# A change to a kernel

A Trainium2 kernel in raw Bass. Each change is traced through the code before it is run; then its result is given, and at the end why.

## The inputs

From the reference program:

~~~python
D_MODEL = 1024
BATCH = 1
SEQ = 256
DEPTH = 2
GRID_W = 64
CTX_LEN = 256
HEAD_DIM = 64
MIX_WIDTH = D_MODEL
A_HEADS = MIX_WIDTH // (2 * HEAD_DIM)
A_WIDTH = A_HEADS * HEAD_DIM
DECAY_LORA = 64
ICLR_LORA = 64
GATE_LORA = 128
B_HEADS = MIX_WIDTH // (2 * HEAD_DIM)
B_KV_HEADS = 2
WINDOW = 128
BLOCK = 128
C_HEADS = MIX_WIDTH // (2 * HEAD_DIM)
NA_KH = 8
NA_KW = 16
NA_QC = 16
NA_KC = 32
D_HEADS = MIX_WIDTH // (2 * HEAD_DIM)
D_KV_HEADS = 2
D_FF = 4 * D_MODEL
ROPE_BASE = 10000.0
NORM_EPS = 1e-6
GN_EPS = 64e-5
NEG_INF = -1e30
ATTN_SCALE = HEAD_DIM ** -0.5
N_EVEN = (DEPTH + 1) // 2
N_ODD = DEPTH // 2
A_IN = 3 * A_WIDTH + 2 * DECAY_LORA + 2 * ICLR_LORA + GATE_LORA
B_IN = (B_HEADS + 2 * B_KV_HEADS) * HEAD_DIM
C_IN = 3 * C_HEADS * HEAD_DIM
D_IN = (D_HEADS + 2 * D_KV_HEADS) * HEAD_DIM
EVEN_IN = A_IN + B_IN
ODD_IN = C_IN + D_IN
DEPTH_2 = 1
NSA_HEADS = 8
NSA_KV_GROUPS = 2
NSA_GROUP = NSA_HEADS // NSA_KV_GROUPS
NSA_HEAD_DIM = 64
ROPE_THETA = 500000.0
def setup_inputs(seed=0):
    out = dict(first_inputs(seed))
    for name, value in second_inputs(seed + 1).items():
        if name != "x":
            out[name + "_2"] = value
    return out
def setup_inputs(seed=0):
    import zlib
    import numpy as np
    out = dict(_drawn_inputs(seed))
    spreads = {}
    factors = {'a_w2': 8.0,
     'a_a0': 4.377,
     'a_gn_w': 3.195,
     'a_gn_b': 6.48,
     'b_sink': 8.0,
     'd_q_gain': 8.0,
     'd_k_gain': 8.0,
     'norm_mix_w_2': 4.207,
     'cmp_pe_k_2': 64.0,
     'cmp_pe_v_2': 64.0,
     'ret_gn_w_2': 8.0,
     'norm_ffn_w_2': 13.117,
     'ffn_conv_b_2': 26.881,
     'norm_final_w_2': 7.788,
     'c_rpb': 3.006}
    for name, (base, spread) in spreads.items():
        noise = np.random.default_rng([zlib.crc32(name.encode()), seed]).standard_normal(out[name].shape)
        drawn = base * np.exp(spread * noise) if base else spread * noise
        out[name] = jnp.asarray(drawn.astype(out[name].dtype))
    for name, factor in factors.items():
        out[name] = (out[name] * factor).astype(out[name].dtype)
    return out
~~~

## The kernel

This version passes the check below. Parts that the changes do not touch are left out, as marked.

~~~python
def program(nc, I, C, out):
    import math
# ... lines 3 to 33 stand in the diff
    ENG = [PE, VE, SC, GP]
    def done():
        return [q.last() for q in ENG if q.last() is not None]
    def barrier():
        t = done()
        for q in ENG:
            q.owed = [x for x in t if x[0] is not q] + q.owed
    n_sem = [0]
    def new_sem():
        n_sem[0] += 1
        return ctx.enter_context(nc.semaphore(f"s_d{n_sem[0]}"))
    def load(q, pairs, after=()):
        s = new_sem()
        for i, (dst, src) in enumerate(pairs):
            q.add(lambda e, dst=dst, src=src: e.dma_start(dst, src).then_inc(s, 16) and None,
                  after if i == 0 else (), compute=False)
        return ("dma", s, 16 * len(pairs))
    top = [0]
    def sb(*shape):
        n = 1
        for x in shape:
            n *= x
        a = arena[:, top[0]:top[0] + n]
        top[0] += n
        assert top[0] <= AREA, top[0]
        if len(shape) == 2:
            a = a.rearrange("p (a b) -> p a b", a=shape[0])
# ... lines 61 to 66 stand in the diff
        return idle.pop(0)
    def give(b, *t):
        idle.append((b, t))
    def mm(o, l, r, start=True, stop=True, after=(), skip=False):
        return PE.add(lambda e: e.matmul(o, l, r, start=start, stop=stop, skip_group_check=skip), after)
    def tr(o, i, idn, after=()):
        return PE.add(lambda e: e.transpose(o, i, idn), after)
    def act(o, i, f, after=(), **k):
        return SC.add(lambda e: e.activation(o, i, f, **k), after)
    def tt(o, a, b, op, after=(), q=VE):
        return q.add(lambda e: e.tensor_tensor(o, a, b, op), after)
# ... lines 78 to 81 left out
    def stt(o, a, s, b, op0, op1, after=(), q=VE):
        return q.add(lambda e: e.scalar_tensor_tensor(out=o, in0=a, scalar=s, in1=b, op0=op0, op1=op1), after)
    def cp(o, i, after=(), q=VE):
        if q is SC:
            return act(o, i, ACT.Copy, after)
        return q.add(lambda e: e.tensor_copy(o, i), after)
    def recip(o, i, after=()):
        return VE.add(lambda e: e.reciprocal(o, i), after)
    def rmax(o, i, after=()):
        return VE.add(lambda e: e.tensor_reduce(o, i, AX.X, MAX), after)
    def zero(o, after=(), q=GP, v=0.0):
        return q.add(lambda e: e.memset(o, v), after)
    flip = [0]
# ... lines 95 to 118 stand in the diff
    ring_at = [0]
    live = list(range(NSLOT))
    class Slot:
        pass
    def wload(parts):
        s = live[ring_at[0] % len(live)]
        ring_at[0] += 1
        for i, (dst, src) in enumerate(parts(RING[s])):
            SP.add(lambda e, dst=dst, src=src, s=s: e.dma_start(dst, src).then_inc(ring_sem[s], 16) and None,
# ... lines 128 to 141 stand in the diff
        def parts(r):
            v = r[:, 0:nk * tot].rearrange("p (k f) -> p k f", k=nk)
            at, res = 0, []
            for c0, n in pieces:
                res.append((v[:, :, at:at + n], W[0:nk * 128, c0:c0 + n].rearrange("(k p) f -> p k f", p=128)))
# ... lines 147 to 167 stand in the diff
        return load(SC, [(H[:, 0:2, :], I["x"][0].rearrange("(t p) d -> p t d", p=128)),
                         (H[:, 2:4, :], I["ctx"][0].rearrange("(t p) d -> p t d", p=128))], after)
    t_h = load_h()
    mark = top[0]
    VR = [sb(128) for _ in range(4)]
    place, row, pairs = {}, 0, []
    def vec(name, ap):
        nonlocal row
        n = ap.shape[0]
        place[name] = (row, n)
# ... lines 178 to 203 left out
        place[g] = (row, 1)
# ... lines 205 to 209 left out
    b, free = take()
    for i in range(4):
        n = min(128, row - i * 128)
        t = tr(b[:, i * 128:i * 128 + n], VR[i][0:n, :], ident[0:n, 0:n], [t_v, t_id, *free] if i == 0 else ())
    t = cp(VC[:, 0:row], b[:, 0:row], [t])
    give(b, t)
    def col(name, j=0, n=1):
        r = place[name][0]
        return VC[:, r + j:r + j + n]
    t = act(SV[:, :, 0], col("c", 0, 8), ACT.Silu, [t, zero(SV)])
    t_sv = act(SV[:, :, 1], col("c_ctx", 0, 8), ACT.Silu)
    barrier()
# ... lines 222 to 228 stand in the diff
                t = mm(b[q:q + 32, 0:256], SV[:, k, :], w.v[:, k, :], k < 4, k >= 4, [w.tok, t_sv, *free] if k == 0 else ())
            wfree(w, t)
            r = arow[s % 2]
            t = cp(r, b[:, 0:256], [t, arow_free[s % 2]], SC)
            give(b, t)
            b, free = take()
            for f in range(2):
                t = mm(b[:, 2 * f:2 * f + 2], r[:, f * 128:f * 128 + 128], sel, after=[t, t_id, *free])
            arow_free[s % 2] = t
            bias = col("b_ada" + str(i), 2 * s, 2).unsqueeze(2).to_broadcast([128, 2, 2])
            t = tt(MOD[i][:, 2 * s:2 * s + 2, :], b[:, 0:4].rearrange("p (a s) -> p a s", s=2), bias, ADD, [t])
# ... lines 240 to 250 left out
    def spread(vecs, dst, after=()):
        for half in range(2):
# ... lines 253 to 259 left out
    def gate_rows(i, g, part, d, streams):
        t = tt(DER[:, d, :, :], MOD[i][:, part * 8:part * 8 + 8, :],
               col(g + str(i), 0, 8).unsqueeze(2).to_broadcast([128, 8, 2]), MUL, done())
        for s in range(streams):
            spread(lambda k: DER[:, d, k, s:s + 1], GB[:, s, :], [t])
        return [SC.last(), VE.last()]
    def rstd_of(x, n, eps, k, junk, after=()):
        a, b_ = tiny[:, 4 * k:4 * k + 1], tiny[:, 4 * k + 1:4 * k + 2]
        t = act(junk, x, ACT.Square, after, accum_out=a)
        t = ts(b_, a, 1.0 / n, eps, MUL, ADD, [t])
        t = act(b_, b_, ACT.Sqrt, [t])
        return recip(tiny[:, 4 * k + 2:4 * k + 3], b_, [t]), tiny[:, 4 * k + 2:4 * k + 3]
    def turn(src, ntok, dst, gain=None, shift=None, after=(), nf=8):
        for k in range(ntok):
            for q in range(0, nf, 4):
                b, free = take()
# ... lines 276 to 288 stand in the diff
                        t1 = act(o, i, ACT.Identity, [t], scale=g, bias=shift(q + j, s) if shift else 0.0)
                    elif shift:
                        t1 = ts(o, i, g, shift(q + j, s), MUL, ADD, [t])
# ... lines 292 to 297 stand in the diff
        xn, junk = sb(ntok, 1024), sb(1024)
# ... lines 299 to 322 stand in the diff
        m = top[0]
        junk = sb(1024)
        for k in range(ntok):
            t, r = rstd_of(O[:, k, :], 1024, 1e-6, k, junk, after if k == 0 else ())
            t = stt(O[:, k, :], O[:, k, :], r, GB[:, 0 if k < 2 else 1, :], MUL, MUL, [t])
            t = tt(H[:, k, :], H[:, k, :], O[:, k, :], ADD, [t])
        top[0] = m
        return t
    def ffn(i, ntok):
        n = ntok * 128
# ... lines 333 to 363 stand in the diff
        ready, obank = {}, [None]
        def first(i):
            it = items[i]
            n = it["n"]
            b, free = take()
            for x, (l, r, c0, c1) in enumerate(it["mms"]):
                t = mm(b[:, c0:c1], l, r, x == 0, x == len(it["mms"]) - 1,
                       [*free, *(after if i == 0 else ())] if x == 0 else ())
            s = st[:, i % NP, :]
            p = P[i % NP][:, 0:n]
# ... lines 374 to 391 left out
        def second(i):
# ... lines 393 to 398 left out
            nk = len(it["kts"])
# ... lines 400 to 403 left out
        def third(i):
# ... lines 405 to 414 left out
            if it["close"] is not None:
                tv = cp(it["close"], b[:, 0:256], [t])
# ... lines 417 to 425 left out
        top[0] = m
    def rotate(x, n, R, cos, sin, tmp, after, outs=None):
        b, free = take()
        t = mm(b[:, 0:n], R, x, after=[*after, *free])
        t1 = tt(tmp, b[:, 0:n], sin, MUL, [t])
        give(b, t1)
        tt(x, x, cos, MUL)
        for i, o in enumerate(outs or ()):
            s = slice(64 * i, 64 * i + 64)
            t = tt(o[s], x[s], tmp[s], ADD)
        return t if outs else tt(x, x, tmp, ADD)
    def head_sums(x, sq, n, after, scale=None):
        k = {} if scale is None else {"scale": scale}
        t = act(sq, x, ACT.Square, after, **k)
        b, free = take()
        t = mm(b[:, 0:n], bones, sq, after=[t, *free])
        return b, t
    stores = []
    run(modulation(0, 0, 8))
# ... lines 445 to 456 stand in the diff
    t_z = zero(qZ, done())
    t_c = load(SC, [(Rx, C["Rax"]), (cosx, C["cosax"]), (sinx, C["sinax"]), (wmask, C["wmask"]),
                    (snk[0:1, :], I["b_sink"])], done())
    tt(mu0, col("a_mu_prev", 0, 15), col("a_mu_next", 0, 15), ADD)
    ts(mu0, mu0, -1.0, 1.0, MUL, ADD)
    W = I["w_in_even"][0]
    first_w = done()
# ... lines 464 to 470 stand in the diff
        i = b[:, :].rearrange("p (s t) -> p s t", s=2)
        t = act(pA[:, j, :], b[:, :], ACT.Identity, [t], scale=mu0[:, j:j + 1])
        stt(o[:, :, 1:256], i[:, :, 0:255], col("a_mu_prev", j), o[:, :, 1:256], MUL, ADD, [t])
        t = stt(o[:, :, 0:255], i[:, :, 1:256], col("a_mu_next", j), o[:, :, 0:255], MUL, ADD)
        give(b, t)
# ... lines 476 to 482 stand in the diff
        for i in range(2):
            s = slice(64 * i, 64 * i + 64)
            t = ts(qZ[s, 2 * j + i, 256:512], b[s, 256:512], 0.125, None, MUL)
# ... lines 486 to 501 stand in the diff
    t = zero(one, (), VE, 1.0)
    t = mm(b[:, 0:8], one[0:1, :], snk[0:1, :], after=[t, t_c, *free])
    snkb = sb(8)
    t = cp(snkb, b[:, 0:8], [t])
    give(b, t)
    m = top[0]
    tmp = sb(256)
    t = [t_c, *done()]
    for j in range(4):
        rotate(qB[:, j, :], 256, Rx, cosx, sinx, tmp, t, [qZ[:, 2 * j + i, 0:256] for i in range(2)])
# ... lines 512 to 516 left out
    for pair in range(4):
# ... lines 518 to 526 left out
        for h in (2 * pair, 2 * pair + 1):
            po, g = 64 * (h % 2), h // 4
            for qt in range(2):
                q = qZ[:, h, 256 + qt * 128:256 + qt * 128 + 128]
                items.append(dict(
                    n=256, mms=[(q, kB[:, g, 256:512], 0, 256)],
                    sink=snkb[:, h:h + 1], po=po, oc=qt * 128, begin=True, end=True,
                    kts=[(k * 128, 128, vB[:, 2 + k, g * 64:g * 64 + 64]) for k in range(2)],
                    open=h % 2 == 0 and qt == 0, close=OT[:, 4 + pair, 256:512] if h % 2 and qt else None))
    attend(items, done())
    barrier()
    top[0] = m_b
# ... lines 539 to 545 stand in the diff
            n *= x
        for i, (a0, a1) in enumerate(spare):
            if a1 - a0 >= n:
                spare[i] = (a0 + n, a1)
                keep, top[0] = top[0], a0
                r = sb(*shape)
                top[0] = keep
                return r
        return sb(*shape)
    sets = []
    for _ in range(4):
        z = Slot()
        z.P, z.Q, z.T, z.TT, z.LT, z.LK, z.MB, z.MK = [sp(NCH, 128) for _ in range(8)]
        zero(z.P, done())
        z.free = [zero(z.Q)]
# ... lines 561 to 582 left out
        b, free = take()
# ... lines 584 to 590 left out
        b, free = take()
# ... lines 592 to 601 left out
    def unit(z, p, d, half, prepared):
        c0 = half * NCH
        w0, w1 = c0 * 64, c0 * 64 + 256
        arv = ar[d].rearrange("p a (c t) -> p c a t", t=64)[:, c0:c0 + NCH]
        bev, kav, vv = (a[:, c0:c0 + NCH, :] for a in (c8(be[d]), c8(ka[d]), Vbd))
        for h0, h1 in HV:
            cp(z.P[h0:h1, :, h0:h1], bev[h0:h1], [*z.free, *prepared], SC)
            cp(z.Q[h0:h1, :, h0:h1], kav[h0:h1], [*z.free, *prepared], GP)
        dep = [SC.last(), GP.last(), *prepared, *z.free]
# ... lines 611 to 619 left out
        b, free = take()
# ... lines 621 to 642 left out
        b, t1 = product(at_(z.LK), at_(vv), [t])
        t1 = cp(z.Q, v4(b), [t1], SC)
# ... lines 645 to 670 left out
        for h0, h1 in HV:
# ... lines 672 to 674 left out
        z.free = done()
# ... lines 676 to 723 left out
        b, free = take()
# ... lines 725 to 730 left out
    def chain(p, finished, pn):
        dep = finished
        yacc, tmp = OT[:, p, :], pA[:, p, :]
        z = [FF[d][:, order[d][0], :] for d in range(2)]
        for i in range(1, 8):
# ... lines 736 to 752 left out
            z, dep = zn, [tz]
            yield
        chains.pop(0)
        b, free = take()
# ... lines 757 to 769 left out
        b, free = take()
# ... lines 771 to 775 left out
    for p in range(4):
# ... lines 777 to 781 left out
        chains.append(p)
        pending = [chain(p, done(), PN)]
    run(*pending)
# ... lines 785 to 802 stand in the diff
    bias = sb(2, 8, 256)
    rp = I["c_rpb"]
    pairs = []
    for qt in range(2):
        for rq in range(2):
            for h in range(8):
                src = bass.AP(tensor=rp.tensor, offset=rp.offset + (h * 15 + 7 - (2 * qt + rq)) * 31 + 15 - 63,
                              ap=[[1, 64], [31, 4], [1, 64]])
# ... lines 811 to 816 stand in the diff
    W = I["w_in_odd"][0]
    first_w = done()
# ... lines 819 to 825 stand in the diff
            s = slice(64 * i, 64 * i + 64)
            t = ts(qC[s, 2 * j + i, :], b[s, 0:256], 0.125, None, MUL, None, [t, t_z])
        give(b, t)
# ... lines 829 to 835 stand in the diff
        give(b, t)
# ... lines 837 to 866 stand in the diff
    tmp, sq = sb(512), sb(512)
    qg = sb(1)
    ts(qg, col("d_q_gain"), 0.125, None, MUL)
    for x, n, g, o in [(qD[:, j, :], 256, qg, [qZ[:, 2 * j, :], qZ[:, 2 * j + 1, :]]) for j in range(4)] + \
            [(kD[:, j, :], 512, col("d_k_gain"), None) for j in range(2)]:
        b, t = head_sums(x, sq[:, 0:n], n, done())
        t = ts(tmp[:, 0:n], b[:, 0:n], 1.0 / 64, 1e-6, MUL, ADD, [t])
        give(b, t)
        t = act(tmp[:, 0:n], tmp[:, 0:n], ACT.Sqrt, [t])
        recip(tmp[:, 0:n], tmp[:, 0:n], [t])
# ... lines 877 to 879 left out
    top[0] = m
    items = []
    for kind in "CD":
        for pair in range(4):
            for h in (2 * pair, 2 * pair + 1):
                po, g = 64 * (h % 2), h // 4
                for qt in range(2):
                    s = slice(qt * 128, qt * 128 + 128)
# ... lines 888 to 890 left out
                    else:
                        mms = [(qZ[:, h, s], kD[:, g, :], 0, 512)]
                        kts = [(k * 128, 128, vD[:, k, g * 64:g * 64 + 64]) for k in range(4)]
                    dst = OT[:, (0 if kind == "C" else 4) + pair, :]
                    items.append(dict(n=512, mms=mms, po=po, oc=qt * 128, begin=True, end=True, kts=kts,
# ... lines 896 to 904 stand in the diff
    ffn(1, 2)
    norm_turn(2, lambda f, s: col("norm_mix_w_2", f), None)
    W = I["w_in_2"][0]
    Z = sb(2, 1024)
    ga = sb(2, 2048)
    m_n = top[0]
    first_w = done()
# ... lines 912 to 922 stand in the diff
                    (w2k[:, :, 0:64], I["cmp_w2_k_2"][0].rearrange("(t p) d -> p t d", p=128)),
                    (w2k[:, :, 64:128], I["cmp_w2_k_2"][0].rearrange("(t p) d -> p t d", p=128)),
                    (w2v, I["cmp_w2_v_2"][0].rearrange("(t p) d -> p t d", p=128))], done())
    q, qZ = sb(4, 256), sb(8, 256)
    t_z = zero(qZ, done())
# ... lines 928 to 934 stand in the diff
        give(b, t)
    kv = {}
    for nm, c0 in (("kc", 512), ("vc", 640), ("ks", 768), ("kw", 1024)):
# ... lines 938 to 961 stand in the diff
            [(kv[n_][:, g, :], None) for n_ in ("ks", "kw") for g in range(2)]:
        rotate(x, 256, Rn, cosn, sinn, tmp, t, o)
        t = [VE.last()]
# ... lines 965 to 967 left out
    for nm, pe, w1 in (("kc", "cmp_pe_k_2", "cmp_w1_k_2"), ("vc", "cmp_pe_v_2", "cmp_w1_v_2")):
        dep = done()
        for h in range(2):
            v = kv[nm][:, h, :].rearrange("p (c s) -> p s c", s=16)
            for par in range(2):
                s = slice(par * 64, par * 64 + 64)
                for e_ in range(2):
                    tt(blk[s, e_ * 8:e_ * 8 + 8, h, :], v[s, par::2, e_:e_ + 15],
# ... lines 976 to 982 stand in the diff
            wfree(w, t)
        t = act(hid[0:30, :], b[0:30, 0:256], ACT.Gelu_apprx_tanh, [t])
        give(b, t)
        b, free = take()
        for k in range(2):
            t = tr(b[:, k * 32:k * 32 + 30], hid[0:30, k * 128:k * 128 + 128], ident[0:30, 0:30], [t, *free])
        t = cp(hidT, b[:, 0:64].rearrange("p (k c) -> p k c", k=2)[:, :, 0:30], [t])
        give(b, t)
        b, free = take()
# ... lines 992 to 1002 left out
    for pair in range(4):
        for h in (2 * pair, 2 * pair + 1):
            po, g = 64 * (h % 2), h // 4
            for qt in range(2):
                s = slice(qt * 128, qt * 128 + 128)
# ... lines 1008 to 1010 left out
                items.append({**base, "n": 15, "mms": [(ql, kcT[:, g * 15:g * 15 + 15], 0, 15), (ident, cm[:, qt, 0:15], 0, 15)],
                              "m01": c01[:, qt, 0:15], "gate": gt[:, qt, 3 * h:3 * h + 1], "kts": [(0, 15, vcm[0:15, g, :])],
                              "begin": True, "open": h % 2 == 0 and qt == 0})
                for bi, (kn, vo) in enumerate((("ks", 0), ("kw", 128))):
                    items.append({**base, "n": n, "mms": [(ql, kv[kn][:, g, 0:n], 0, n), (ident, caus, n - 128, n)],
                                  "gate": gt[:, qt, 3 * h + 1 + bi:3 * h + 2 + bi],
# ... lines 1017 to 1031 stand in the diff
                z = Z[:, m_, c * 256:c * 256 + 256]
                if add:
                    t1 = tt(g, bs[m_][0][:, 0:256], g, MUL, [t])
                    tt(z, z, g, ADD)
# ... lines 1036 to 1042 stand in the diff
    dec = sb(4, 384)
    gw = sb(1024)
    t_c = load(SC, [(Rr, C["Rret"]), (cosr, C["cosret"]), (sinr, C["sinret"]), (dec, C["dec"])], done())
    spread(lambda k: col("ret_gn_w_2", k), gw, done())
    qr, kr, vr, gr = sb(4, 256), sb(4, 256), sb(2, 1024), sb(2, 1024)
    for dst, c0, sc in ((qr, 1304, 1.0), (kr, 1816, 128 ** -0.5)):
# ... lines 1049 to 1055 stand in the diff
            give(b, t)
    for dst, c0, f in ((vr, 2328, ACT.Copy), (gr, 3352, ACT.Silu)):
# ... lines 1058 to 1064 stand in the diff
    tmp = sb(256)
    t = [t_c, *done()]
    for x in [qr[:, j, :] for j in range(4)] + [kr[:, j, :] for j in range(4)]:
        rotate(x, 256, Rr, cosr, sinr, tmp, t)
        t = [VE.last()]
    ST = [sb(384) for _ in range(2)]
    oR, junk = sb(2, 1024), sb(256)
    st_free = [(), ()]
    for h in range(4):
        s = ST[h % 2]
        b, free = take()
# ... lines 1076 to 1079 left out
        for i in range(2):
# ... lines 1081 to 1089 left out
            k0 = 4 * (2 * h + i)
            a0, a1, a2 = [tiny[:, k0 + x:k0 + x + 1] for x in range(3)]
            t1 = act(o, b[:, 0:256], ACT.Copy, [t1], accum_out=a0)
            give(b, t1)
            ts(a0, a0, -1.0 / 256, None, MUL, None, [t1])
            t1 = ts(o, o, a0, None, ADD)
            t1 = act(junk, o, ACT.Square, [t1], accum_out=a1)
            t1 = ts(a1, a1, 1.0 / 256, 1e-6, MUL, ADD, [t1])
            t1 = act(a1, a1, ACT.Sqrt, [t1])
# ... lines 1099 to 1108 stand in the diff
        for m_ in range(2):
            b, t = tm(w, 0, 256, zT, m_, r)
            t1 = tt(H[:, m_, c * 256:c * 256 + 256], H[:, m_, c * 256:c * 256 + 256], b[:, 0:256], ADD, [t])
            give(b, t1)
        wfree(w, t)
# ... lines 1114 to 1128 stand in the diff
        t = act(u, b[:, 0:256], ACT.Identity, [t, *u_free[j % 3]], scale=col("ffn_conv_w_2", 88 + j), bias=col("ffn_conv_b_2", j))
        stt(u[:, 1:256], b[:, 0:255], col("ffn_conv_w_2", 44 + j), u[:, 1:256], MUL, ADD, [t])
# ... lines 1131 to 1143 stand in the diff
        t = tt(H[:, k, :], H[:, k, :], O[:, k, :], ADD, done())
# ... lines 1145 to 1170 stand in the diff
    block.scalar(lambda e: emit(SC, e))
    block.gpsimd(lambda e: emit(GP, e))
    block.vector(lambda e: emit(VE, e))
    block.tensor(lambda e: emit(PE, e))
    ctx.close()
def tables():
    import numpy as np
    f = np.float32
# ... lines 1179 to 1224 left out
    for l in range(6):
        s_ = 1 << l
# ... lines 1227 to 1247 left out
def kernel(**inputs):
# ... lines 1249 to 1253 left out
    arrays, I, C = {}, {}, {}
    for name in _INS:
        a = np.ascontiguousarray(inputs[name])
        arrays["in_" + name] = a
        I[name] = nc.dram_tensor("in_" + name, a.shape, mybir.dt.float32, kind="ExternalInput").ap()
    for name, a in tables().items():
        arrays["t_" + name] = a
        C[name] = nc.dram_tensor("t_" + name, a.shape, mybir.dt.float32, kind="ExternalInput").ap()
# ... lines 1262 to 1265 left out
~~~

## The check

Each version is built for the chip and then run in the instruction-level simulator with its race detector on. The run must end, and the outputs must be finite and agree with the reference within bounds. A version can fail by a data race, a semaphore race, a deadlock, NaN or inf, wrong values, a read of memory that it has not written, or a refusal by the build. The simulator fills memory that was never written with NaN and refuses most reads of bytes that still belong to an earlier tile.

## Change 1, to the kernel above

~~~diff
--- before.py
+++ after.py
@@ -3,31 +3,42 @@
     import concourse.bass as bass
     from concourse import mybir
     from contextlib import ExitStack
-    F32 = mybir.dt.float32
+    F32, F32R = mybir.dt.float32, mybir.dt.float32r
     ALU = mybir.AluOpType
     ACT = mybir.ActivationFunctionType
     AX = mybir.AxisListType
     MUL, ADD, SUB, MAX = ALU.mult, ALU.add, ALU.subtract, ALU.max
     ctx = ExitStack()
     AREA = 53200
+    WIN = []
+    with ExitStack() as under:
+        for i in range(AREA // 2048):
+            WIN.append(under.enter_context(nc.sbuf_tensor(f"window{i}", [128, 2048], F32R)))
     arena = ctx.enter_context(nc.sbuf_tensor("arena", [128, AREA], F32))
     banks = [ctx.enter_context(nc.psum_tensor(f"bank{i}", [128, 512], F32)) for i in range(8)]
+    class Op:
+        def __init__(self, fn, waits, compute):
+            self.fn, self.waits, self.compute, self.marked, self.value = fn, waits, compute, False, 0
     class Queue:
         def __init__(self, name, chain):
             self.name, self.chain, self.ops, self.tail, self.owed = name, chain, [], None, []
             self.sem = ctx.enter_context(nc.semaphore("s_" + name))
-        def add(self, fn, after=(), compute=True):
-            waits = [t for t in after if t is not None] + self.owed
-            self.owed = []
-            if self.chain and compute and self.tail is not None:
-                waits.append((self, self.tail))
+        def add(self, fn, after=(), compute=True, place=None):
+            waits = [t for t in after if t is not None]
+            if place is None:
+                waits += self.owed
+                self.owed = []
             for t in waits:
                 if t[0] != "dma":
-                    t[0].ops[t[1]][2] = True
-            self.ops.append([fn, waits, False])
-            if compute:
-                self.tail = len(self.ops) - 1
-            return (self, len(self.ops) - 1)
+                    t[1].marked = True
+            op = Op(fn, waits, compute)
+            if place is None:
+                self.ops.append(op)
+            else:
+                self.ops.insert(self.ops.index(place) + 1, op)
+            if compute and (place is None or place is self.tail):
+                self.tail = op
+            return (self, op)
         def last(self):
             return None if self.tail is None else (self, self.tail)
     PE, VE, SC, GP, SP = Queue("pe", False), Queue("ve", True), Queue("sc", True), Queue("gp", True), Queue("sp", False)
@@ -61,6 +72,22 @@
         elif len(shape) == 3:
             a = a.rearrange("p (a b c) -> p a b c", a=shape[0], b=shape[1])
         return a
+    def sb_aligned(*shape):
+        top[0] = (top[0] + 2047) // 2048 * 2048
+        return sb(*shape)
+    def rr(a, dt=None):
+        c = a.offset % AREA
+        span = sum((n - 1) * step for step, n in list(a.ap)[1:])
+        assert c // 2048 == (c + span) // 2048 < len(WIN), (c, span)
+        w = WIN[c // 2048][:, :]
+        if dt is not None:
+            w = w.bitcast(dt)
+        ap = [list(x) for x in a.ap]
+        ap[0][0] = w.ap[0][0]
+        return bass.AP(tensor=w.tensor, offset=(a.offset // AREA) * 2048 + c % 2048, ap=ap)
+    class Pair:
+        def __init__(self, hi, lo):
+            self.hi, self.lo = hi, lo
     idle = [(b, ()) for b in banks]
     def take():
         assert idle, "no bank"
@@ -95,24 +122,30 @@
     def ev(o, i, after=()):
         flip[0] ^= 1
         return cp(o, i, after, SC if flip[0] else VE)
+    def split(raw, hi, lo, after, q=None):
+        t = act(rr(hi), raw, ACT.Copy, after)
+        return tt(rr(lo), raw, rr(hi, F32), SUB, [t], q=q or VE)
+    xt_at = top[0]
+    XT, XH = sb(8, 512), sb(8, 512)
+    X = Pair(XH, XT)
+    NSLOT = 4
+    RING = [sb(2048) for _ in range(NSLOT)]
+    ring_top = top[0]
+    HIGH = [sb(2048) for _ in range(3)]
+    high_top = top[0]
     h_at = top[0]
     H = sb(4, 1024)
-    xt_at = top[0]
-    XT = sb(8, 512)
+    gb_at = top[0]
+    GB = sb(2, 1024)
     VC = sb(512)
     MOD = [sb(48, 2), sb(48, 2)]
     DER = sb(4, 8, 2)
-    gb_at = top[0]
-    GB = sb(2, 1024)
     SV = sb(8, 32)
     arow, arow_free = [sb(256), sb(256)], [None, None]
     sel = sb(2)
     tiny = sb(64)
     ident = sb(128)
     bones = sb(128)
-    NSLOT = 4
-    RING = [sb(2048) for _ in range(NSLOT)]
-    ring_top = top[0]
     ring_sem = [new_sem() for _ in range(NSLOT)]
     ring_n = [0] * NSLOT
     ring_free = [()] * NSLOT
@@ -128,14 +161,33 @@
                    ring_free[s] if i == 0 else (), compute=False)
             ring_n[s] += 16
         w = Slot()
-        w.i, w.ap, w.tok = s, RING[s], ("dma", ring_sem[s], ring_n[s])
+        w.i, w.ap, w.tok, w.high = s, RING[s], ("dma", ring_sem[s], ring_n[s]), None
         return w
     def wfree(w, t):
         ring_free[w.i] = (t,)
-    def cols(W, c0, n, k0=0, nk=8):
+        if w.high is not None:
+            high_free[w.high] = (t,)
+    high_free, high_at = [()] * 3, [0]
+    early = [None]
+    def part_ways(w, n):
+        i = high_at[0] % 3
+        high_at[0] += 1
+        raw, hi = w.ap[:, 0:n], HIGH[i][:, 0:n]
+        sc, ve = early[0] or (None, None)
+        t = SC.add(lambda e: e.activation(rr(hi), raw, ACT.Copy), [w.tok, *high_free[i]], place=sc)
+        t = VE.add(lambda e: e.tensor_tensor(rr(raw), raw, rr(hi, F32), SUB), [t], place=ve)
+        early[0] = (SC.ops[-1], VE.ops[-1])
+        w.high, w.tok = i, t
+        return hi
+    def cols(W, c0, n, k0=0, nk=8, whole=False):
         src = W[k0 * 128:(k0 + nk) * 128, c0:c0 + n].rearrange("(k p) f -> p k f", p=128)
         w = wload(lambda r: [(r[:, 0:nk * n].rearrange("p (k f) -> p k f", k=nk), src)])
         w.v = w.ap[:, 0:nk * n].rearrange("p (k f) -> p k f", k=nk)
+        if whole:
+            early[0] = (SC.ops[-1], VE.ops[-1]) if VE.ops else None
+        else:
+            w.v = Pair(part_ways(w, nk * n).rearrange("p (k f) -> p k f", k=nk), w.v)
+        w.nk = nk
         return w
     def cols_of(W, pieces, nk=8):
         tot = sum(n for _, n in pieces)
@@ -147,21 +199,34 @@
                 at += n
             return res
         w = wload(parts)
-        w.v = w.ap[:, 0:nk * tot].rearrange("p (k f) -> p k f", k=nk)
+        v = w.ap[:, 0:nk * tot].rearrange("p (k f) -> p k f", k=nk)
+        w.v = Pair(part_ways(w, nk * tot).rearrange("p (k f) -> p k f", k=nk), v)
+        w.nk = nk
         return w
-    def fm(w, f0, xT, n, after=()):
-        b, free = take()
-        nk = w.v.shape[1]
-        for k in range(nk):
-            t = mm(b[:, 0:n], w.v[:, k, f0:f0 + 128], xT[:, k, 0:n], k == 0, k == nk - 1,
-                   [w.tok, *free, *after] if k == 0 else ())
+    def mm3(o, l, r, start, stop, after=()):
+        mm(o, rr(l[0]), rr(r[0]), start, False, after)
+        mm(o, rr(l[0]), rr(r[1]), False, False)
+        return mm(o, rr(l[1]), rr(r[0]), False, stop)
+    def fm(w, f0, x, n, after=()):
+        b, free = take()
+        for k in range(w.nk):
+            t = mm3(b[:, 0:n], [a[:, k, f0:f0 + 128] for a in (w.v.hi, w.v.lo)], [a[:, k, 0:n] for a in (x.hi, x.lo)],
+                    k == 0, k == w.nk - 1, [w.tok, *free, *after] if k == 0 else ())
         return b, t
-    def tm(w, f0, nf, xT, tok, after=()):
-        b, free = take()
-        nk = w.v.shape[1]
-        for k in range(nk):
-            t = mm(b[:, 0:nf], xT[:, k, tok * 128:tok * 128 + 128], w.v[:, k, f0:f0 + nf], k == 0, k == nk - 1,
-                   [w.tok, *free, *after] if k == 0 else ())
+    def tm(w, f0, nf, x, tok, after=()):
+        b, free = take()
+        s = slice(tok * 128, tok * 128 + 128)
+        for k in range(w.nk):
+            t = mm3(b[:, 0:nf], [a[:, k, s] for a in (x.hi, x.lo)], [a[:, k, f0:f0 + nf] for a in (w.v.hi, w.v.lo)],
+                    k == 0, k == w.nk - 1, [w.tok, *free, *after] if k == 0 else ())
+        return b, t
+    def by_tokens(w, f0, x, ntok, tmp):
+        b, t = fm(w, f0, x, ntok * 128)
+        t = cp(tmp[:, 0:ntok * 128], b[:, 0:ntok * 128], [t], SC)
+        give(b, t)
+        b, free = take()
+        for k in range(ntok):
+            t = tr(b[:, k * 128:k * 128 + 128], tmp[:, k * 128:k * 128 + 128], ident, [t, *free] if k == 0 else ())
         return b, t
     t_id = load(SC, [(ident, C["ident"]), (bones, C["bones"]), (sel, C["sel"])])
     def load_h(after=()):
@@ -222,7 +287,7 @@
     top[0] = mark
     def modulation(i, f0=0, f1=24):
         for s in range(f0, f1):
-            w = cols(I["w_ada"][i], s * 256, 256)
+            w = cols(I["w_ada"][i], s * 256, 256, whole=True)
             b, free = take()
             for k in range(8):
                 q = 32 * (k % 4)
@@ -276,13 +341,13 @@
                 for j in range(4):
                     t = tr(b[:, j * 128:j * 128 + 128], src[:, k, (q + j) * 128:(q + j) * 128 + 128], ident,
                            [*after, *free] if j == 0 else ())
+                hi, lo = [a[:, q:q + 4, k * 128:k * 128 + 128] for a in (dst.hi, dst.lo)]
                 if gain is None:
-                    tv = ev(dst[:, q:q + 4, k * 128:k * 128 + 128],
-                            b[:, :].rearrange("p (a c) -> p a c", a=4), [t])
+                    tv = split(b[:, :].rearrange("p (a c) -> p a c", a=4), hi, lo, [t])
                     give(b, tv)
                     continue
                 for j in range(4):
-                    o, i = dst[:, q + j, k * 128:k * 128 + 128], b[:, j * 128:j * 128 + 128]
+                    o, i = dst.lo[:, q + j, k * 128:k * 128 + 128], b[:, j * 128:j * 128 + 128]
                     s = 0 if k < 2 else 1
                     g = gain(q + j, s)
                     if q:
@@ -292,6 +357,7 @@
                     else:
                         t1 = ts(o, i, g, None, MUL, None, [t])
                 give(b, t1)
+                split(lo, hi, lo, [t1])
         return [SC.last(), VE.last()]
     def norm_turn(ntok, gain, shift, after=()):
         m = top[0]
@@ -299,24 +365,28 @@
         for k in range(ntok):
             t, r = rstd_of(H[:, k, :], 1024, 1e-6, k, junk, [*after, *done()] if k == 0 else ())
             t = ts(xn[:, k, :], H[:, k, :], r, None, MUL, None, [t])
-        r = turn(xn, ntok, XT, gain, shift, [t, *done()])
+        r = turn(xn, ntok, X, gain, shift, [t, *done()])
         barrier()
         top[0] = m
         return r
-    def out_proj(parts, xT, ntok, O, after):
+    def out_proj(parts, x, ntok, O, after, ready=None, add=False):
         for c in range(4):
             bs = [take() for _ in range(ntok)]
-            for pi, (W, k0, nk) in enumerate(parts):
+            at, tot = 0, sum(p[2] for p in parts)
+            for W, k0, nk in parts:
                 w = cols(W, c * 256, 256, k0, nk)
                 for k in range(nk):
                     for m_ in range(ntok):
                         b, free = bs[m_]
-                        t = mm(b[:, 0:256], xT[:, k0 + k, m_ * 128:m_ * 128 + 128], w.v[:, k, :],
-                               pi == 0 and k == 0, pi == len(parts) - 1 and k == nk - 1,
-                               [w.tok, *free, *after] if k == 0 else ())
+                        s = slice(m_ * 128, m_ * 128 + 128)
+                        dep = [w.tok, *free, *after] if k == 0 else []
+                        t = mm3(b[:, 0:256], [a[:, at, s] for a in (x.hi, x.lo)], [a[:, k, :] for a in (w.v.hi, w.v.lo)],
+                                at == 0, at == tot - 1, dep + (ready[at] if ready and c == 0 else []))
+                    at += 1
                 wfree(w, t)
             for m_ in range(ntok):
-                te = ev(O[:, m_, c * 256:c * 256 + 256], bs[m_][0][:, 0:256], [t])
+                o, i = O[:, m_, c * 256:c * 256 + 256], bs[m_][0][:, 0:256]
+                te = tt(o, o, i, ADD, [t]) if add else ev(o, i, [t])
                 give(bs[m_][0], te)
         return [SC.last(), VE.last()]
     def add_normed(O, ntok, after):
@@ -333,31 +403,34 @@
         gains(i, "g_pre_ff", 4, 1)
         norm_turn(ntok, lambda f, s: DER[:, 1, f, s:s + 1], lambda f, s: MOD[i][:, 24 + f, s:s + 1])
         m = top[0]
-        h1 = sb(32, n)
-        for s in range(16):
-            w = cols(I["w_ff1"][i], s * 256, 256)
-            for f in range(2):
-                b, t = fm(w, f * 128, XT, n, done() if s == 0 and f == 0 else ())
-                j = 2 * s + f
-                if j % 2:
-                    t1 = act(h1[:, j, :], b[:, 0:n], ACT.Relu, [t])
-                    tt(h1[:, j, :], h1[:, j, :], h1[:, j, :], MUL, [t1], q=GP)
-                else:
-                    t1 = act(h1[:, j, :], b[:, 0:n], ACT.Relu, [t])
-                    tt(h1[:, j, :], h1[:, j, :], h1[:, j, :], MUL, [t1])
-                give(b, t1)
-            wfree(w, t)
-        gate_rows(i, "g_post_ff", 5, 3, 1 if ntok == 2 else 2)
+        nt = 8192 // n
+        h1 = Pair(sb_aligned(nt, n), sb_aligned(nt, n))
         O = sb(ntok, 1024)
         W = I["w_ff2"][i]
-        r = out_proj([(W, 0, 8), (W, 8, 8), (W, 16, 8), (W, 24, 8)], h1, ntok, O, [VE.last(), GP.last()])
+        for part in range(32 // nt):
+            ready = []
+            for j in range(nt):
+                if j % 2 == 0:
+                    w = cols(I["w_ff1"][i], (part * nt + j) * 128, 256)
+                b, t = fm(w, (j % 2) * 128, X, n, done() if j == 0 else ())
+                if j % 2:
+                    wfree(w, t)
+                raw, hi = h1.lo[:, j, :], h1.hi[:, j, :]
+                t1 = act(raw, b[:, 0:n], ACT.Relu, [t])
+                give(b, t1)
+                t1 = tt(raw, raw, raw, MUL, [t1], q=GP)
+                ready.append([split(raw, hi, raw, [t1])])
+            parts = [(W, part * nt + k, 8) for k in range(0, nt, 8)]
+            if part == 32 // nt - 1:
+                gate_rows(i, "g_post_ff", 5, 3, 1 if ntok == 2 else 2)
+            r = out_proj(parts, h1, ntok, O, (), ready, part > 0)
         add_normed(O, ntok, r)
         barrier()
         top[0] = m
     def attend(items, after):
         m = top[0]
         NP, NT = 4, 3
-        P = [sb(512) for _ in range(NP)]
+        P = [GB.rearrange("p a b -> p (a b)")[:, i * 512:i * 512 + 512] for i in range(NP)]
         PT = [sb(512) for _ in range(NT)]
         st = sb(NP, 8)
         p_free, pt_free = [()] * NP, [()] * NT
@@ -445,12 +518,14 @@
     gains(0, "g_pre_mix", 1, 0)
     norm_turn(4, lambda f, s: DER[:, 0, f, s:s + 1], lambda f, s: MOD[0][:, f, s:s + 1], [t_h])
     m_layer = top[0]
-    OT = sb(8, 512)
+    OT = sb_aligned(8, 512)
+    m_out = top[0]
     pA = sb(15, 512)
     m_b = top[0]
     qB, qZ = sb(4, 256), sb(8, 512)
     kB = sb(2, 512)
     vB = sb(4, 128)
+    PT0 = GB[:, 0, 0:512]
     Rx, cosx, sinx, wmask = sb(128), sb(256), sb(256), sb(2, 256)
     snk = sb(8)
     mu0 = sb(15)
@@ -464,7 +539,7 @@
     for j in range(15):
         if j % 2 == 0:
             w = cols(W, j * 128, min(256, 1920 - j * 128))
-        b, t = fm(w, (j % 2) * 128, XT, 512, first_w if j == 0 else ())
+        b, t = fm(w, (j % 2) * 128, X, 512, first_w if j == 0 else ())
         if j % 2 or j == 14:
             wfree(w, t)
         o = pA[:, j, :].rearrange("p (s t) -> p s t", s=2)
@@ -476,7 +551,7 @@
     for j in range(4):
         if j % 2 == 0:
             w = cols(W, 1920 + j * 128, 256)
-        b, t = fm(w, (j % 2) * 128, XT, 512)
+        b, t = fm(w, (j % 2) * 128, X, 512)
         if j % 2:
             wfree(w, t)
         t = ts(qB[:, j, :], b[:, 0:256], 0.125, None, MUL, None, [t, t_z])
@@ -486,16 +561,15 @@
         give(b, t)
     w = cols_of(W, [(2432, 64), (2432, 64), (2496, 64), (2496, 64)])
     for g in range(2):
-        b, t = fm(w, g * 128, XT, 512)
+        b, t = fm(w, g * 128, X, 512)
         t1 = ev(kB[:, g, :], b[:, :], [t])
         give(b, t1)
     wfree(w, t)
     w = cols(W, 2560, 128)
-    for k in range(4):
-        b, t = tm(w, 0, 128, XT, k)
-        t1 = ev(vB[:, k, :], b[:, 0:128], [t])
-        give(b, t1)
+    b, t = by_tokens(w, 0, X, 4, PT0)
     wfree(w, t)
+    t1 = ev(vB, b[:, :].rearrange("p (k f) -> p k f", k=4), [t])
+    give(b, t1)
     b, free = take()
     zero(tiny[0:1, 63:64], done(), VE)
     one = sb(128)
@@ -539,7 +613,7 @@
     CH0 = math.exp(-0.5)
     NCH = 4
     del live[2:]
-    spare = [(xt_at, xt_at + 4096), (gb_at, gb_at + 2048), (h_at, h_at + 4096), (ring_top - 4096, ring_top)]
+    spare = [(xt_at, xt_at + 8192), (ring_top - 4096, high_top), (h_at, h_at + 4096), (gb_at, gb_at + 2048)]
     def sp(*shape):
         n = 1
         for x in shape:
@@ -785,18 +859,25 @@
     barrier()
     live.extend((2, 3))
     ring_free[2] = ring_free[3] = tuple(done())
+    high_free[:] = [tuple(done())] * 3
+    early[0] = None
     t_h = load_h(done())
-    top[0] = m_layer + 8 * 512
+    top[0] = m_out
+    OP = Pair(sb_aligned(8, 512), OT)
+    early[0] = (SC.ops[-1], VE.ops[-1])
+    for k in range(8):
+        split(OT[:, k, :], OP.hi[:, k, :], OT[:, k, :], done() if k == 0 else ())
+    r = done()
     gate_rows(0, "g_post_mix", 2, 2, 2)
     O = sb(4, 1024)
-    r = out_proj([(I["w_out"][0], 0, 8)], OT, 4, O, done())
+    r = out_proj([(I["w_out"][0], 0, 8)], OP, 4, O, r)
     add_normed(O, 4, [*r, t_h])
     barrier()
     top[0] = m_layer
     ffn(0, 4)
     gains(1, "g_pre_mix", 1, 0)
     norm_turn(4, lambda f, s: DER[:, 0, f, s:s + 1], lambda f, s: MOD[1][:, f, s:s + 1])
-    OT = sb(8, 256)
+    OT = sb_aligned(8, 256)
     m_c = top[0]
     Rx, cosx, sinx, cmask, flipm = sb(128), sb(256), sb(256), sb(256), sb(128)
     t_c = load(SC, [(Rx, C["Rax"]), (cosx, C["cosax"]), (sinx, C["sinax"]), (cmask, C["cmask"]), (flipm, C["flip"])], done())
@@ -811,6 +892,7 @@
                 pairs.append((bias[rq * 64:rq * 64 + 64, qt, h, :].rearrange("p (a b) -> p a b", a=4), src))
     t_b = load(SC, pairs)
     qC, kC, vC = sb(8, 256), sb(4, 512), sb(4, 512)
+    PT0 = GB[:, 0, 0:512]
     qD, qZ, kD, vD = sb(4, 256), sb(8, 256), sb(2, 512), sb(4, 128)
     zero(qC, done())
     t_z = zero(qZ)
@@ -819,7 +901,7 @@
     for j in range(4):
         if j % 2 == 0:
             w = cols(W, j * 128, 256)
-        b, t = fm(w, (j % 2) * 128, XT, 256, first_w if j == 0 else ())
+        b, t = fm(w, (j % 2) * 128, X, 256, first_w if j == 0 else ())
         if j % 2:
             wfree(w, t)
         for i in range(2):
@@ -829,7 +911,7 @@
     for j in range(4):
         if j % 2 == 0:
             w = cols(W, 512 + j * 128, 256)
-        b, t = fm(w, (j % 2) * 128, XT, 512)
+        b, t = fm(w, (j % 2) * 128, X, 512)
         if j % 2:
             wfree(w, t)
         t = ev(kC[:, j, :], b[:, :], [t])
@@ -837,30 +919,29 @@
     for j in range(2):
         w = cols(W, 1024 + j * 256, 256)
         for k in range(4):
-            b, t = tm(w, 0, 256, XT, k)
+            b, t = tm(w, 0, 256, X, k)
             t1 = ev(vC[:, k, j * 256:j * 256 + 256], b[:, 0:256], [t])
             give(b, t1)
         wfree(w, t)
     for j in range(4):
         if j % 2 == 0:
             w = cols(W, 1536 + j * 128, 256)
-        b, t = fm(w, (j % 2) * 128, XT, 256)
+        b, t = fm(w, (j % 2) * 128, X, 256)
         if j % 2:
             wfree(w, t)
         t = ev(qD[:, j, :], b[:, 0:256], [t])
         give(b, t)
     w = cols_of(W, [(2048, 64), (2048, 64), (2112, 64), (2112, 64)])
     for g in range(2):
-        b, t = fm(w, g * 128, XT, 512)
+        b, t = fm(w, g * 128, X, 512)
         t1 = ev(kD[:, g, :], b[:, :], [t])
         give(b, t1)
     wfree(w, t)
     w = cols(W, 2176, 128)
-    for k in range(4):
-        b, t = tm(w, 0, 128, XT, k)
-        t1 = ev(vD[:, k, :], b[:, 0:128], [t])
-        give(b, t1)
+    b, t = by_tokens(w, 0, X, 4, PT0)
     wfree(w, t)
+    t1 = ev(vD, b[:, :].rearrange("p (k f) -> p k f", k=4), [t])
+    give(b, t1)
     for qt in range(2):
         tt(bias[:, qt, :, :], bias[:, qt, :, :], cmask.unsqueeze(1).to_broadcast([128, 8, 256]), ADD, [t_c, t_b], q=GP)
     m = top[0]
@@ -896,9 +977,13 @@
                                       open=h % 2 == 0 and qt == 0, close=dst if h % 2 and qt else None))
     attend(items, done())
     top[0] = m_c
+    OP = Pair(sb_aligned(8, 256), OT)
+    for k in range(0, 8, 2):
+        split(OT[:, k:k + 2, :], OP.hi[:, k:k + 2, :], OT[:, k:k + 2, :], done() if k == 0 else ())
+    r = done()
     gate_rows(1, "g_post_mix", 2, 2, 1)
     O = sb(2, 1024)
-    r = out_proj([(I["w_out"][1], 0, 8)], OT, 2, O, done())
+    r = out_proj([(I["w_out"][1], 0, 8)], OP, 2, O, r)
     add_normed(O, 2, r)
     barrier()
     top[0] = m_layer
@@ -912,11 +997,11 @@
     for j in range(8):
         w = cols(W, 4376 + j * 256, 256)
         for k in range(2):
-            b, t = tm(w, 0, 256, XT, k, first_w if j == 0 else ())
+            b, t = tm(w, 0, 256, X, k, first_w if j == 0 else ())
             t1 = act(ga[:, k, j * 256:j * 256 + 256], b[:, 0:256], ACT.Sigmoid, [t])
             give(b, t1)
         wfree(w, t)
-    oN = sb(4, 256)
+    oN, oNh = sb_aligned(4, 256), sb(4, 256)
     Rn, cosn, sinn, caus, cm, c01 = sb(128), sb(256), sb(256), sb(128), sb(2, 16), sb(2, 16)
     w2k, w2v = sb(2, 128), sb(2, 64)
     t_c = load(SC, [(Rn, C["Rnsa"]), (cosn, C["cosnsa"]), (sinn, C["sinnsa"]), (caus, C["caus"]), (cm, C["cmpm"]), (c01, C["cmp01"]),
@@ -928,7 +1013,7 @@
     for j in range(4):
         if j % 2 == 0:
             w = cols(W, j * 128, 256)
-        b, t = fm(w, (j % 2) * 128, XT, 256)
+        b, t = fm(w, (j % 2) * 128, X, 256)
         if j % 2:
             wfree(w, t)
         t = ts(q[:, j, :], b[:, 0:256], 0.125, None, MUL, None, [t])
@@ -938,24 +1023,23 @@
         kv[nm] = sb(2, 256)
         w = cols_of(W, [(c0, 64), (c0, 64), (c0 + 64, 64), (c0 + 64, 64)])
         for g in range(2):
-            b, t = fm(w, g * 128, XT, 256)
+            b, t = fm(w, g * 128, X, 256)
             t1 = ev(kv[nm][:, g, :], b[:, 0:256], [t])
             give(b, t1)
         wfree(w, t)
     vsw = sb(2, 256)
     w = cols_of(W, [(896, 128), (1152, 128)])
     for k in range(2):
-        b, t = tm(w, 0, 256, XT, k)
+        b, t = tm(w, 0, 256, X, k)
         t1 = ev(vsw[:, k, :], b[:, 0:256], [t])
         give(b, t1)
     wfree(w, t)
     gt = sb(2, 24)
-    w = cols(W, 1280, 24)
-    for k in range(2):
-        b, t = tm(w, 0, 24, XT, k)
-        t1 = act(gt[:, k, :], b[:, 0:24], ACT.Sigmoid, [t])
-        give(b, t1)
+    w = cols(W, 1280, 128)
+    b, t = by_tokens(w, 0, X, 2, GB[:, 0, :])
     wfree(w, t)
+    t1 = act(gt, b[:, 0:256].rearrange("p (k f) -> p k f", k=2)[:, :, 0:24], ACT.Sigmoid, [t])
+    give(b, t1)
     tmp = sb(256)
     t = [t_c, *done()]
     for x, o in [(q[:, j, :], [qZ[:, 2 * j, :], qZ[:, 2 * j + 1, :]]) for j in range(4)] + \
@@ -976,7 +1060,7 @@
                        col(pe, e_ * 8, 8)[s].unsqueeze(2).to_broadcast([64, 8, 15]), ADD, dep)
         b, free = take()
         for half in range(2):
-            w = cols(I[w1][0], 0, 256, half * 8, 8)
+            w = cols(I[w1][0], 0, 256, half * 8, 8, whole=True)
             for k in range(8):
                 t = mm(b[0:30, 0:256], blk[:, half * 8 + k, :, :], w.v[:, k, :], half == 0 and k == 0, half == 1 and k == 7,
                        [w.tok, VE.last(), *free] if k == 0 else ())
@@ -1017,15 +1101,15 @@
                                   "kts": [(k * 128, 128, vsw[:, k, vo + g * 64:vo + g * 64 + 64]) for k in range(qt + 1)],
                                   "end": bi == 1, "close": oN[:, pair, :] if bi == 1 and h % 2 and qt else None})
     attend(items, done())
-    def branch(Wb, xT, nk, g0, add, after):
+    def branch(Wb, x, nk, g0, add, after):
         for c in range(4):
             bs = [take() for _ in range(2)]
             w = cols(Wb, c * 256, 256, 0, nk)
             for k in range(nk):
                 for m_ in range(2):
                     b, free = bs[m_]
-                    t = mm(b[:, 0:256], xT[:, k, m_ * 128:m_ * 128 + 128], w.v[:, k, :], k == 0, k == nk - 1,
-                           [w.tok, *free, *after] if k == 0 else ())
+                    t = mm3(b[:, 0:256], [a[:, k, m_ * 128:m_ * 128 + 128] for a in (x.hi, x.lo)],
+                            [a[:, k, :] for a in (w.v.hi, w.v.lo)], k == 0, k == nk - 1, [w.tok, *free, *after] if k == 0 else ())
             wfree(w, t)
             for m_ in range(2):
                 g = ga[:, m_, g0 + c * 256:g0 + c * 256 + 256]
@@ -1036,7 +1120,8 @@
                 else:
                     t1 = tt(z, bs[m_][0][:, 0:256], g, MUL, [t])
                 give(bs[m_][0], t1)
-    branch(I["w_nsa_branch_2"][0], oN, 4, 0, False, done())
+    t = split(oN, oNh, oN, done())
+    branch(I["w_nsa_branch_2"][0], Pair(oNh, oN), 4, 0, False, [t])
     barrier()
     top[0] = m_n
     Rr, cosr, sinr = sb(128), sb(256), sb(256)
@@ -1049,7 +1134,7 @@
         for j in range(4):
             if j % 2 == 0:
                 w = cols(W, c0 + j * 128, 256)
-            b, t = fm(w, (j % 2) * 128, XT, 256)
+            b, t = fm(w, (j % 2) * 128, X, 256)
             if j % 2:
                 wfree(w, t)
             t = ts(dst[:, j, :], b[:, 0:256], sc, None, MUL, None, [t, *done()])
@@ -1058,7 +1143,7 @@
         for j in range(4):
             w = cols(W, c0 + j * 256, 256)
             for k in range(2):
-                b, t = tm(w, 0, 256, XT, k)
+                b, t = tm(w, 0, 256, X, k)
                 t1 = act(dst[:, k, j * 256:j * 256 + 256], b[:, 0:256], f, [t])
                 give(b, t1)
             wfree(w, t)
@@ -1099,10 +1184,10 @@
             recip(a2, a1, [t1])
             stt(o, o, a2, gw[:, h * 256:h * 256 + 256], MUL, MUL)
             tt(o, o, gr[:, i, h * 256:h * 256 + 256], MUL)
-    oT = sb(8, 256)
+    oT = Pair(*[XH[:, i:i + 4, :].rearrange("p a (b c) -> p (a b) c", b=2) for i in (0, 4)])
     r = turn(oR, 2, oT, after=done())
     branch(I["w_ret_branch_2"][0], oT, 8, 1024, True, r)
-    zT = sb(8, 256)
+    zT = Pair(*[XT[:, i:i + 4, :].rearrange("p a (b c) -> p (a b) c", b=2) for i in (0, 4)])
     r = turn(Z, 2, zT, after=done())
     for c in range(4):
         w = cols(I["w_mix_out_2"][0], c * 256, 256)
@@ -1114,15 +1199,15 @@
     barrier()
     top[0] = m_layer
     norm_turn(2, lambda f, s: col("norm_ffn_w_2", f), None)
-    aT = sb(22, 256)
+    aT = Pair(sb_aligned(24, 256), sb(24, 256))
     U = [sb(256) for _ in range(3)]
-    u_free = [()] * 3
+    u_free, ready = [()] * 3, []
     W = I["w_ffn_up_2"][0]
     first_w = done()
     for j in range(44):
         if j % 2 == 0:
             w = cols(W, j * 128, 256)
-        b, t = fm(w, (j % 2) * 128, XT, 256, first_w if j == 0 else ())
+        b, t = fm(w, (j % 2) * 128, X, 256, first_w if j == 0 else ())
         if j % 2:
             wfree(w, t)
         u = U[j % 3]
@@ -1131,13 +1216,16 @@
         t = stt(u[:, 2:256], b[:, 0:254], col("ffn_conv_w_2", j), u[:, 2:256], MUL, ADD)
         give(b, t)
         if j < 22:
-            t = act(aT[:, j, :], u, ACT.Silu, [t])
+            t = act(aT.lo[:, j, :], u, ACT.Silu, [t])
+            u_free[j % 3] = (t,)
         else:
-            t = tt(aT[:, j - 22, :], aT[:, j - 22, :], u, MUL, [t], q=GP)
-        u_free[j % 3] = (t,)
+            a, ah = aT.lo[:, j - 22, :], aT.hi[:, j - 22, :]
+            t = tt(a, a, u, MUL, [t], q=GP)
+            u_free[j % 3] = (t,)
+            ready.append([split(a, ah, a, [t])])
     W = I["w_ffn_down_2"][0]
     O = sb(2, 1024)
-    out_proj([(W, 0, 8), (W, 8, 8), (W, 16, 6)], aT, 2, O, done())
+    out_proj([(W, 0, 8), (W, 8, 8), (W, 16, 6)], aT, 2, O, (), ready)
     gw, junk, fin = sb(1024), sb(1024), sb(2, 1024)
     spread(lambda k: col("norm_final_w_2", k), gw, done())
     for k in range(2):
@@ -1145,26 +1233,35 @@
         t, r = rstd_of(H[:, k, :], 1024, 1e-6, k, junk, [t])
         t = stt(fin[:, k, :], H[:, k, :], r, gw, MUL, MUL, [t])
         stores.append(load(SP, [(out[0, k * 128:k * 128 + 128, :], fin[:, k, :])], [t]))
-    SP.ops.append([None, stores, False])
+    SP.ops.append(Op(None, stores, False))
     for q_ in ENG + [SP]:
-        n, q_.value = 0, []
+        if q_.chain:
+            prev = None
+            for op in q_.ops:
+                if op.compute:
+                    if prev is not None:
+                        op.waits.append((q_, prev))
+                        prev.marked = True
+                    prev = op
+    for q_ in ENG + [SP]:
+        n = 0
         for op in q_.ops:
-            n += op[2]
-            q_.value.append(n)
+            n += op.marked
+            op.value = n
     def emit(q_, e):
         seen = {}
-        for fn, waits, marked in q_.ops:
+        for op in q_.ops:
             need = {}
-            for w_ in waits:
-                s_, v_ = (w_[1], w_[2]) if w_[0] == "dma" else (w_[0].sem, w_[0].value[w_[1]])
+            for w_ in op.waits:
+                s_, v_ = (w_[1], w_[2]) if w_[0] == "dma" else (w_[0].sem, w_[1].value)
                 if seen.get(id(s_), (s_, 0))[1] < v_ and need.get(id(s_), (s_, 0))[1] < v_:
                     need[id(s_)] = (s_, v_)
             for i_, (s_, v_) in need.items():
                 e.wait_ge(s_, v_)
                 seen[i_] = (s_, v_)
-            if fn is not None:
-                ins = fn(e)
-                if marked:
+            if op.fn is not None:
+                ins = op.fn(e)
+                if op.marked:
                     ins.then_inc(q_.sem, 1)
     block = ctx.enter_context(nc.Block())
     block.sync(lambda e: emit(SP, e))
~~~

### Trace

1. The diff, in order.
- Head: 25 `WIN` tensors of [128, 2048] F32R, released before `arena` is allocated. Queue entries become `Op` objects, with insertion through `place`.
- `sb_aligned`, `rr`, `Pair`: F32R views of arena columns.
- `split`; layout: XT, XH, four RING, three HIGH, then H and GB.
- `part_ways`, `cols`, `cols_of`, `mm3`, `fm`, `tm`, `by_tokens`: hi/lo products; HIGH slots guarded by `high_free`.
- `modulation`: `whole=True`. `turn`, `norm_turn`, `out_proj`: pairs, plus `ready` and `add`.
- `ffn`: h1 in parts. `attend`: P lies in GB.
- Even layer: aligned OT, PT0 in GB, a new `spare`, OP. Odd layer: the same, but for `spare`.
- Third layer: oN/oNh, 128 gate columns, oT in XH, zT in XT, aT as a pair.
- Tail: the same-queue chain and semaphore values are computed from final list order.

2. Views. A window is 8192 bytes; 25 of them span 51200 columns, while the arena has 53200 (212800 bytes). This relies on the arena reusing the released base address, which is the visible purpose of `under`. `rr` keeps the column modulo 2048, takes the partition from `a.offset // AREA`, and sets the row step to the window's. XT is 0..4096, XH 4096..8192, RING 8192..16384, HIGH 16384..22528, all on 2048 boundaries. For `turn`, `[:, 0:4, k*128:...]` spans 3*512+127 = 1663, and q=4 starts at 2048. The assertion holds there and for weights of 8*256 = 2048.

3. Legality. `split` writes hi from ScalarE as F32R, then lo on VectorE as F32R from raw and hi. In the `gain is None` branch raw is PSUM and hi is SBUF, so only one tensor input is PSUM, within the limit that the Trainium skill gives for VectorE. Matmuls take both operands through `rr`, with fp32 PSUM output of at most 512 columns. `mm3` raises start only on the first of its products and stop only on the last, one accumulation per bank. Hi*hi + hi*lo + lo*hi drops only lo*lo, so the values stay close.

4. Can early insertion deadlock? Take weight n. Its SC op is put after the SC entry held in `early[0]`, normally the one recorded at the previous `cols` call, and waits for `w.tok` and `high_free[i]`. The HIGH owner, if any, is the third split weight back, n-3 or earlier, whose `wfree` ran before call n-2; its matmuls depend on operations created earlier still. The DMA waits for ring owner n-4. First trip: after eight whole weights, weight 8 is inserted at the call for weight 7 and its load waits for weight 4's matmuls, created before. Middle trip: in `ffn` each pair j, j+1 frees its weight before the next `cols`. Last: the down projection's 6-row part follows a freed 8-row part. Every wait points backwards in creation time, so no cycle forms.

5. Are semaphore values right after insertion? Values are assigned in `for op in q_.ops` after all insertions, and the chained queues get `op.waits.append((q_, prev))` from list order. A non-tail insertion can leave `last()` pointing at an earlier operation, for instance when the place is a DMA entry. Could a barrier then miss a split? The split touches only HIGH and a ring slot; its reader matmul waits for the VE token and PE's last is in `done()`. Covered.

6. Ring reuse. PE no longer waits for the DMA itself; SC does: `[w.tok, *high_free[i]]`, then VE waits for SC, PE for VE. The next DMA on that slot waits for `ring_free`, the last PE use. Increments of successive loads therefore cannot mix.

7. Recurrent stage. `spare` covers X, RING 2–3 with HIGH, H and GB. Only `whole` modulation weights are visible there, restricted by `del live[2:]`. Afterwards `high_free[:] = [tuple(done())] * 3`, the ring guards are renewed and H reloaded after `done()`. `early[0]` is set again after that, so inserted splits also wait for `done()`. Space: spare grows by 10240, as does the fixed area below it; OT's alignment costs 30720-30530 = 190 columns if the hidden lines hold no lasting allocation. The stage's total cannot be formed because much of it is left out.

8. `ffn(0,4)`: nt = 16. hi is 30720..38912, lo 38912..47104, O ends at 51200; `add_normed` adds 1024, making 52224 of 53200. `spread`'s scratch, if any, is unseen. Bytes: 53200-52224 = 976 columns, 3904 bytes spare per partition.
Part 0, j=0: Relu to lo, GP squares it, SC makes hi, VE leaves lo, token in `ready[0]`. Part 1, j=0: does Relu overwrite lo while part 0's projection reads it? Relu waits for `fm`'s last matmul, queued behind those reads; the Trainium skill says matmuls complete in program order. The last j=15 likewise.

9. O in part 1: `tt(o, o, i, ADD, [t])` runs on VE, while part 0 wrote some O on SC through `ev`. VE's later `split` operations wait for later SC operations in a chained queue, which orders those writes. `ready[at]` is indexed 0..15 and used at c=0; later c follow on PE.

10. GB. `by_tokens` writes PT0 on SC after a layer barrier; transposes read it; `attend(items, done())` gates the first matmul before P is written. `gate_rows` rewrites GB only after `done()`. The B-stage attention has 50463+1536+32 = 52031 columns, or 52287 should tmp stay: 913 columns, 3652 bytes left.

11. OP. Even: hi 34816..38912 replaces pA, and the first split waits for `done()`. `r = done()` follows the splits and feeds the first matmul. Odd: hi starts at 32768, which is aligned, again behind `done()`.

12. Third layer. oN starts at 36864 and oNh fills the same window's second 1024. oT's halves are 4096..6144 and 6144..8192, written after `done()`, when X's projections are over. zT uses XT. Gate columns 1280..1408 exist, since later slices start at 1304 and beyond; only 0:24 are read.

13. Final part. aT hi is 30720..36864, lo 36864..43008; with U, O, gw, junk and fin the top is 49920. j=22 multiplies lo[0] on GP, then splits it; j=43 fills `ready[21]`. Parts of 8+8+6 use exactly 22 entries. `u_free` holds the GP token where GP reads u.

14. Weighing. No certain fault appears. The riskiest new access is the inserted write of HIGH ahead of barriers; `[w.tok, *high_free[i]]` closes it. What remains is the unseen space in the recurrent stage and whether the builder accepts the overlapping F32R windows. The forecast is that the version passes.

Verdict before the run: it passes the check (chance of passing: 77 in 100).

### Result

The version passed the check.

## Why change 1 passed

A near version deadlocked:

~~~text
DeadlockException: Deadlock detected!
simulate(): machine quiescent with 9 timeline(s) still parked — deadlock:
  Core 0: SP waits for PE, PE waits for ACT, ACT waits for SP.
  Core 0: SP is stuck at I-392 (DMACopy, kernel.py:160): s_pe (Sem100) is 1106 and must be >= 1107. PE I-21256 (Matmult, kernel.py:100) would add 1, but comes 1 instruction after I-21255, where PE is stuck; 294 more instructions would add to it.
  Core 0: PE is stuck at I-21255 (Matmult, kernel.py:100): s_sc (Sem102) is 1017 and must be >= 1019. ACT I-3437 (Activation, kernel.py:177) would add 1, but comes 1 instruction after I-3436, where ACT is stuck; 320 more instructions would add to it.
[cut]
~~~

From that version to this one:

~~~diff
--- before.py
+++ after.py
@@ -184,5 +184,7 @@
         w = wload(lambda r: [(r[:, 0:nk * n].rearrange("p (k f) -> p k f", k=nk), src)])
         w.v = w.ap[:, 0:nk * n].rearrange("p (k f) -> p k f", k=nk)
-        if not whole:
+        if whole:
+            early[0] = (SC.ops[-1], VE.ops[-1]) if VE.ops else None
+        else:
             w.v = Pair(part_ways(w, nk * n).rearrange("p (k f) -> p k f", k=nk), w.v)
         w.nk = nk
~~~

The delicate point is where a weight's split enters the in-order ScalarE and VectorE lists. `part_ways` inserts at `early[0]`, and its Activation waits for the weight's load. That is safe only if the place is recent, since the load needs a ring slot that PE frees. `early[0] = (SC.ops[-1], VE.ops[-1]) if VE.ops else None` renews the place even for `whole` loads, which split nothing.

The near version lacked it. The line mapping and counts point, likely, to the four `cmp_w1` loads after the 128 gate columns. The first branch weight's split was then inserted at the place taken at the gate weight's call, behind the `vsw` copy on ScalarE and just ahead of the `by_tokens` copy. ACT stopped before that inserted Activation (I-3437). The copy behind it is likely the second of the two missing `s_sc` increments (1017 to 1019), so PE stopped at the first transpose, I-21255. I-21256, the last transpose, would raise `s_pe` to 1107 and free the gate weight's slot. The fourth `cmp_w1` load reuses that slot among four, so SP stopped at I-392, with the branch weight's load queued behind it.

With the line, the place is taken at the fourth `cmp_w1` call, after the copy. The rule comes from the code and the message.

The trace in hindsight. Step 4 decided it: each insertion place dates from the previous `cols` call, or for layer 0's first `w_out` weight from the line that sets `early[0]` again, and what the ring and HIGH guards wait for was created before that place. Its closing reason, "Every wait points backwards in creation time, so no cycle forms", is false: the explicit waits of the near version point backwards too, but the in-order ScalarE queue makes the earlier-created copy wait behind the later-created split. It used whole weights in its first trip but neither quoted the line that renews `early[0]` for them nor traced the `cmp_w1` loads, where the near version hung. Step 14 credited `[w.tok, *high_free[i]]` instead, which protects HIGH and not the placement.

Step 6 is false in "PE no longer waits for the DMA itself": for `whole=True` weights `w.tok` stays the DMA token, and modulation and `cmp_w1` matmuls wait for it. Step 3's "Matmuls take both operands through `rr`" holds for `mm3` only; those same matmuls go through plain `mm` on fp32 operands.

The space sums recount correctly. Steps 7, 8 and 10 leaned partly on left-out lines; the pass settles their space and the builder's acceptance of the overlapping F32R windows, and nothing about the chip.

To carry over. When a change inserts an operation earlier in an in-order queue, check that the insertion place is renewed on every path that takes a ring slot, including loads that insert nothing; otherwise its wait can sit ahead of the work that frees the slot.
